# A change to a kernel

A Trainium2 kernel in raw Bass. Each change is traced through the code before it is run; then its result is given, and at the end why.

## The inputs

From the reference program:

~~~python
D_MODEL = 1024
BATCH = 1
SEQ = 512
DEPTH = 1
DEC_BATCH = 8
DEC_SEQ = 8
PAST_LEN = 1024
PAGE_SIZE = 128
N_HEADS = 16
N_KV_HEADS = 2
HEAD_DIM = 64
GROUP = N_HEADS // N_KV_HEADS
WINDOW = 128
ATTN_BLOCK = WINDOW
Q_W = N_HEADS * HEAD_DIM
KV_W = N_KV_HEADS * HEAD_DIM
CONV_DIM = D_MODEL
CONV_WIDTH = 3
IN_SPLITS = (
    Q_W,
    Q_W + KV_W,
    Q_W + 2 * KV_W,
    Q_W + 2 * KV_W + CONV_DIM,
    Q_W + 2 * KV_W + 2 * CONV_DIM,
    Q_W + 2 * KV_W + 3 * CONV_DIM,
    Q_W + 2 * KV_W + 3 * CONV_DIM + D_MODEL,
)
IN_COLS = Q_W + 2 * KV_W + 3 * CONV_DIM + 2 * D_MODEL
N_EXPERTS = 64
TOP_K = 6
N_GROUPS = 8
TOPK_GROUPS = 4
EXPERT_FF = 256
SHARED_FF = 256
ROUTED_SCALE = 2.5
MOE_BLOCK = 128
PLE_DIM = 256
LN_EPS = 1e-5
DN_ALPHA = (2 * DEPTH) ** 0.25
DN_BETA = (8 * DEPTH) ** -0.25
kernel_name = "hybrid_swa_sink_shortconv_moe_deepnorm_step"
~~~

The reference program's inputs, by name, type and shape:

~~~text
x_prompt: float32 [1, 512, 1024]
x_sample: float32 [8, 8, 1024]
p_prompt: float32 [1, 1, 512, 256]
p_sample: float32 [1, 8, 8, 256]
state_win_k: float32 [1, 8, 128, 2, 64]
state_win_v: float32 [1, 8, 128, 2, 64]
state_conv: float32 [1, 8, 2, 1024]
w_in: float32 [1, 1024, 6400]
attn_sinks: float32 [1, 16]
conv_w: float32 [1, 3, 1024]
w_attn_out: float32 [1, 1024, 1024]
w_conv_out: float32 [1, 1024, 1024]
w_o: float32 [1, 1024, 1024]
ln1_g: float32 [1, 1024]
ln1_b: float32 [1, 1024]
w_router: float32 [1, 1024, 64]
router_bias: float32 [1, 64]
w_e_gate: float32 [1, 64, 1024, 256]
w_e_up: float32 [1, 64, 1024, 256]
w_e_down: float32 [1, 64, 256, 1024]
w_s_gate: float32 [1, 1024, 256]
w_s_up: float32 [1, 1024, 256]
w_s_down: float32 [1, 256, 1024]
w_ple_gate: float32 [1, 1024, 1024]
w_ple_proj: float32 [1, 256, 1024]
ln2_g: float32 [1, 1024]
ln2_b: float32 [1, 1024]
~~~

## The kernel

This version passes the check below. Parts that the changes do not touch are left out, as marked.

~~~python
from contextlib import ExitStack
import numpy as np
import concourse.bass as bass
from concourse import mybir
F32 = mybir.dt.float32
F32R = mybir.dt.float32r
BF16 = mybir.dt.bfloat16
I32 = mybir.dt.int32
U32 = mybir.dt.uint32
ALU = mybir.AluOpType
ACT = mybir.ActivationFunctionType
AX = mybir.AxisListType
P = 128
D = 1024
KC = D // P
SEQ, NB_S, S_S = 512, 8, 8
NS = NB_S * S_S
T = SEQ + NS
HALF = T // 2
NT = (T + P - 1) // P
# ... lines 21 to 27 left out
NE, TOPK, NGRP, TOPG = 64, 6, 8, 4
FF = 256
ROUTED_SCALE = 2.5
ALPHA = 2 ** 0.25
LN_EPS = 1e-5
NPE = NE // 2
SLOT = 64
MAXPASS = NPE + T * TOPK // SLOT + 4
# ... lines 36 to 38 left out
COL_CC, COL_CH = COL_CB + D, COL_CB + 2 * D
COL_GA, COL_GC = COL_CB + 3 * D, COL_CB + 4 * D
# ... lines 41 to 48 stand in the diff
    ident = np.eye(P, dtype=np.float32)
# ... lines 50 to 77 left out
    def __init__(self, base, it=0, per=0):
# ... lines 79 to 82 left out
def decoder_step(nc, x_prompt, x_sample, p_prompt, p_sample, win_k, win_v, conv_state, w_in, sinks,
# ... lines 84 to 87 left out
    with ctx:
        base0 = (nc.sbuf_base + 31) // 32 * 32
        def at(name, shape, dt, off):
            return nc.alloc_sbuf_tensor_at(name, shape, dt, offset=base0 + off)
        def sem(name):
            return ctx.enter_context(nc.semaphore(name))
# ... lines 94 to 153 left out
        ds = sm("ds", [P, 2, 2], F32)
# ... lines 155 to 164 left out
        wj = sm("wj", [P, NT * TOPK], F32)
        tabx = sm("tabx", [P, MAXPASS], U32)
        tabs = sm("tabs", [P, MAXPASS], U32)
        tabw = sm("tabw", [P, MAXPASS], F32)
        n_pass = sm("n_pass", [1, NPE], I32)
        cum_pass = sm("cum_pass", [1, NPE], I32)
        half_all = sm("half_all", [1, 1], I32)
        stats = at("stats", [P, NT, 4, 6], F32, o_stats)
        proj = ctx.enter_context(nc.psum_tensor("proj", [P, 4, 512], F32))
        att = ctx.enter_context(nc.psum_tensor("att", [P, 4, 512], F32))
# ... lines 175 to 202 left out
        o_w2, o_w1, o_w0, o_x = 20480, 69632, 118784, 167936
        res = at("res", [P, NT, D], F32, o_a)
# ... lines 205 to 208 left out
        g1b1 = at("g1b1", [P, 2, D], F32, o_x + 16384)
        p_tok = at("p_tok", [P, NT, PLE], F32, o_x + 26624)
# ... lines 211 to 225 stand in the diff
        cc2 = at("cc2", [P, C2_W], F32, o_w1)
        rbias = at("rbias", [P, NE], F32, o_w1 + 2560)
# ... lines 228 to 231 left out
        iota64, iota128 = cc2[:, 2 * P:2 * P + 64], cc2[:, 2 * P + 64:3 * P + 64]
# ... lines 233 to 240 stand in the diff
        tab_b = at("tab_b", [P, 2, TPAIR, 2, MAXPASS], F32, o_w1 + 4096 + 8 * TPAIR * P)
        next_routing = [o_w1 + 11776]
# ... lines 243 to 247 left out
        scores = rsm("scores", [P, NT, NE], F32)
# ... lines 249 to 261 left out
        eidx = rsm("eidx", [P, NT, 8], U32)
# ... lines 263 to 272 stand in the diff
        base64 = rsm("base64", [P, NPE], F32)
        nmax = rsm("nmax", [P, NPE], F32)
        npass_i = rsm("npass_i", [P, NPE], I32)
        npass_f = rsm("npass_f", [P, NPE], F32)
        cums = [rsm(f"cums{i}", [P, NPE], F32) for i in range(2)]
        slot_j, col_j, code_j = (rsm(n, [P, NTK], F32) for n in ("slot_j", "col_j", "code_j"))
        ssum = rsm("ssum", [P, NT], F32)
# ... lines 280 to 287 left out
        def tile_bank(t):
            return proj[:, t, :] if t < 4 else att[:, 0, :]
# ... lines 290 to 296 stand in the diff
        ld_p, ld_pp, ld_res, ld_rt, ld_ln1, ld_ln2 = (sem(n) for n in ("ld_p", "ld_pp", "ld_res", "ld_rt", "ld_ln1", "ld_ln2"))
        passed = [sem(f"passed{i}") for i in range(5)]
        wo_ready, wo_read = sem("wo_ready"), sem("wo_read")
# ... lines 300 to 306 stand in the diff
        rt_ready, sc_ready, sel_ready, rank_ready, rank_read = (sem(n) for n in (
            "rt_ready", "sc_ready", "sel_ready", "rank_ready", "rank_read"))
        su_ready, ss_ready, hs_ready, hs_hd, hs_ld = (sem(n) for n in ("su_ready", "ss_ready", "hs_ready", "hs_hd", "hs_ld"))
        pw_in = [sem(f"pw_in{i}") for i in range(2)]
# ... lines 311 to 316 stand in the diff
        xtr, xt_a, xt_d = sem("xtr"), sem("xt_a"), sem("xt_d")
        gu_ready, sg_ready, h_ready, htr, ht_ready = (sem(n) for n in ("gu_ready", "sg_ready", "h_ready", "htr", "ht_ready"))
        y_mm, y_a, y_dv = sem("y_mm"), sem("y_a"), sem("y_dv")
# ... lines 320 to 325 left out
        QUADS = [(t, c) for t in range(NT) for c in range(2)]
        CHUNKS_AT = [(2, 0), (2, 0), (1, 0), (1, 1), (1, 0), (1, 1), (1, 0), (1, 1), (2, 0), (1, 0)]
        def ntok(t):
            return P if t < NT - 1 else NS
# ... lines 330 to 337 left out
        def split_hi(act, g, used=None, count=None):
            act.wait_ge(w_dma[g.par], (g.half + 1) * 32)
            if used is not None:
                act.wait_ge(used, count)
# ... lines 342 to 360 left out
        def pass_counts(e, p):
            return e.value_load(n_pass[0:1, bass.ds(p, 1)], min_val=1, max_val=T // SLOT)
        def half_passes(e):
            return e.value_load(half_all[0:1, 0:1], min_val=NPE // 2, max_val=MAXPASS // 2 - 1)
        @block.sync
        def _(sp):
# ... lines 367 to 404 left out
            sp.dma_start(p_tok[0:NS, NT - 1, :], p_sample[0].rearrange("b s n -> (b s) n")).then_inc(ld_p, 16)
# ... lines 406 to 409 left out
            sp.dma_start(res[:, 0:NT - 1, :], xp).then_inc(ld_res, 16)
            sp.dma_start(res[0:NS, NT - 1, :], xs).then_inc(ld_res, 16)
# ... lines 412 to 414 left out
            sp.dma_start(g1b1[:, 0, :], ln1_g[0].partition_broadcast(P)).then_inc(ld_ln1, 16)
            sp.dma_start(g1b1[:, 1, :], ln1_b[0].partition_broadcast(P)).then_inc(ld_ln1, 16)
# ... lines 417 to 420 left out
            sp.dma_start(rbias[:, :], router_bias[0].partition_broadcast(P)).then_inc(ld_rt, 16)
# ... lines 422 to 426 left out
            for t in range(NT):
                w = ntok(t)
# ... lines 429 to 436 stand in the diff
                src = w[0][bass.ds(p * 2 + e, 1)].rearrange("o (r c) n -> r (o c n)", c=c)
                sp.dma_start(w_exp[i][:, k, e, :], src).then_inc(w_exp_in[n], 16)
            def part_landed(p, n):
# ... lines 440 to 473 stand in the diff
                    part_landed(p, n)
                    load_part(p, i, n)
                sp.wait_ge(y_mm, done)
                past(nc.sync, 4)
# ... lines 478 to 488 stand in the diff
                dst = y_prompt[0, t * P:(t + 1) * P] if t < NT - 1 else y_sample.rearrange("b s n -> (b s) n")
                sp.dma_start(dst, res[0:w, t, :]).then_inc(y_out, 16)
            sp.wait_ge(y_out, NT * 16)
        @block.gpsimd
        def _(pool):
# ... lines 494 to 508 left out
            for i in range(2):
# ... lines 510 to 539 stand in the diff
            pool.wait_ge(x_zero, 1)
            def gather(k, i, n):
                nc.gpsimd.tensor_copy(gidx_col[i][:, :], tabx[:, bass.ds(k, 1)]).then_inc(idx_ready, 1)
                pool.wait_ge(idx_ready, n)
                past(nc.gpsimd, 3)
                pool.indirect_dma_start(out=xg[:, :, :].rearrange("p q c -> p (q c)"), out_offset=None, in_=x2_d[:, :],
# ... lines 546 to 552 stand in the diff
            k_half = half_passes(pool)
            with pool.Fori(0, k_half) as it:
                for i in range(2):
# ... lines 556 to 559 left out
                    nc.gpsimd.tensor_copy(sidx_col[i][:, :], tabs[:, bass.ds(k, 1)]).then_inc(idx_ready, 1)
# ... lines 561 to 564 left out
                    pool.wait_ge(y_a, k + 2)
                    pool.wait_ge(y_dv, k + 2)
                    past(nc.gpsimd, 3)
                    pool.indirect_dma_start(out=acc_d[:, :], out_offset=bass.IndirectOffsetOnAxis(ap=sidx_col[i][:, 0:1], axis=0),
                                            in_=ysb[:, i, :], in_offset=None, bounds_check=2 * T - 1, oob_is_err=False,
                                            compute_op=ALU.add).then_inc(scattered, 16)
# ... lines 571 to 574 left out
            pool.wait_ge(res_done, 1)
# ... lines 576 to 586 left out
        def _(act):
# ... lines 588 to 687 left out
            with act.Fori(0, 4) as it:
# ... lines 689 to 694 left out
                for i in range(2):
                    act.wait_ge(mg_ready, it * 2 + 2 + i)
                    nc.scalar.activation(row(merged_hi, it * 2 + i), prod[i][:, :], ACT.Copy).then_inc(mg_hi, 1)
# ... lines 698 to 700 left out
            nc.scalar.activation(pt_hi[:, :, SEQ:T], att[:, 3, 0:2 * NS].rearrange("p (c n) -> p c n", c=2),
                                 ACT.Copy).then_inc(p_hi, 1)
            act.wait_ge(mm_ready[1], G_WO)
            for j in range(3):
                split_hi(act, Step(G_WO + j + 1), wo_ready, j * NT + 1)
                if j == 0:
                    act.wait_ge(ld_pp, 16)
                    nc.scalar.activation(pp_hi[:, :, :], pp_raw[:, :, :], ACT.Copy).then_inc(pp_hi_done, 1)
            act.wait_ge(ld_rt, 48)
            nc.scalar.activation(rw_hi[:, :, :], rw_raw[:, :, :], ACT.Copy).then_inc(rw_h, 1)
# ... lines 711 to 716 left out
            for t in range(NT):
                w = ntok(t)
# ... lines 719 to 725 stand in the diff
                    act.wait_ge(x2_tr, n + 1)
                    nc.scalar.activation(xt_hi[:, 4 * c:4 * c + 4, t * P:t * P + w],
                                         proj[:, n % 4, :].rearrange("p (c n) -> p c n", c=4)[:, :, 0:w],
                                         ACT.Copy).then_inc(x2_hi, 1)
                if 1 <= t < 4:
# ... lines 731 to 738 stand in the diff
            logits = att[:, 3, 0:NT * NE].rearrange("p (t n) -> p t n", t=NT)
# ... lines 740 to 772 stand in the diff
                    act.wait_ge(htr, k + 1)
                    nc.scalar.activation(ht_e[:, :, :].rearrange("p c n -> p (c n)"), att[:, 1, 0:FF], ACT.Copy).then_inc(ht_ready, 1)
# ... lines 775 to 781 stand in the diff
        @block.tensor
        def _(pe):
# ... lines 784 to 930 left out
            def tile_products(g, t, x_hi_, x_lo_, out):
                w = ntok(t)
                whi, wlo = (m[:, g.par, :].rearrange("p (c n) -> p c n", c=KC) for m in (w_hi, w_lo))
# ... lines 934 to 938 left out
            def wide_products(whi, wlo, t, half, x_hi_, x_lo_, out):
                w = ntok(t)
                for c in range(2):
                    for n, (x, v) in enumerate(((x_hi_, whi), (x_hi_, wlo), (x_lo_, whi))):
                        last = nc.tensor.matmul(out, x[:, c, t * P:t * P + w], v[:, c, half * 512:(half + 1) * 512],
                                                start=(c == 0 and n == 0), stop=(c == 1 and n == 2))
                return last
# ... lines 946 to 1003 left out
            def shared_half(m, k, cs):
                whi, wlo = (v[k][:, :].rearrange("p (c n) -> p c n", c=KC) for v in (sw_hi, sw_lo))
# ... lines 1006 to 1012 left out
            pe.wait_ge(sw_lo_done, 2)
# ... lines 1014 to 1020 left out
            pe.wait_ge(hs_ready, 1)
# ... lines 1022 to 1036 left out
                last.then_inc(tb_used, 1)
# ... lines 1038 to 1048 stand in the diff
                    for n, (x, v) in enumerate(((xt_hi, whi), (xt_hi, wlo), (xt_lo, whi))):
# ... lines 1050 to 1085 stand in the diff
                gate_up = [w_exp[i][:, 0:2, e, :].rearrange("p k (c n) -> p c k n", c=KC) for e in range(2)]
                down = [w_exp[i][:, 2, e, :].rearrange("p (c n) -> p c n", c=2) for e in range(2)]
                n_of_pair = pass_counts(pe, p)
                for n in range(4):
                    pe.wait_ge(w_exp_in[n], p * 16 + 16)
                past(nc.tensor, 1)
                with pe.Fori(0, n_of_pair):
                    k = pe.snap(count, min_val=0, max_val=MAXPASS - 3)
                    pe.wait_ge(xt_a, k + 1)
                    pe.wait_ge(xt_d, k + 1)
                    for c in range(KC):
                        for e in range(2):
                            last = nc.tensor.matmul(att[e * SLOT:(e + 1) * SLOT, 0, :], xt[:, c, e * SLOT:(e + 1) * SLOT],
                                                    gate_up[e][:, c, :, :], start=(c == 0), stop=(c == KC - 1))
                    last.then_inc(gu_ready, 1)
                    turn(k + 1)
                    pe.wait_ge(h_ready, k + 1)
                    for c in range(2):
                        last = nc.tensor.transpose(att[:, 1, c * P:(c + 1) * P], h_e[:, c:FF:2], ident[:, :])
                    last.then_inc(htr, 1)
                    for n in range(4, 6):
                        pe.wait_ge(w_exp_in[n], p * 16 + 16)
                    pe.wait_ge(ht_ready, k + 1)
                    pe.wait_ge(y_a, k + 1)
                    pe.wait_ge(y_dv, k + 1)
                    for c in range(2):
                        for half in range(2):
                            for e in range(2):
                                last = nc.tensor.matmul(proj[e * SLOT:(e + 1) * SLOT, 2 + half, :],
                                                        ht_e[:, c, e * SLOT:(e + 1) * SLOT],
                                                        down[e][:, c, half * 512:(half + 1) * 512],
# ... lines 1117 to 1127 stand in the diff
                dve.wait_ge(x_hi, n + 1)
                w = ntok(t)
                nc.vector.tensor_tensor(h_lo[:, 4 * c:4 * c + 4, t * P:t * P + w],
                                        att[:, n % 4, :].rearrange("p (c n) -> p c n", c=4)[:, :, 0:w],
                                        h_hi[:, 4 * c:4 * c + 4, t * P:t * P + w].bitcast(F32),
                                        ALU.subtract).then_inc(x_lo, 1)
            dve.wait_ge(tr_conv, 1)
            nc.vector.tensor_copy(cst[:, :, :].rearrange("p c n -> p (c n)"), proj[:, 0, 0:P])
            nc.vector.tensor_copy(cw[:, :], proj[:, 0, P:P + 24]).then_inc(conv_ready, 1)
# ... lines 1137 to 1344 left out
            for j in range(2):
                split_lo(dve, Step(G_WO + j + 1))
                if j == 1:
                    dve.wait_ge(pp_hi_done, 1)
                    nc.vector.tensor_tensor(pp_lo[:, :, :], pp_raw[:, :, :], pp_hi[:, :, :].bitcast(F32),
                                            ALU.subtract).then_inc(pp_lo_done, 1)
                for t in range(NT):
# ... lines 1352 to 1354 left out
                    nc.vector.scalar_tensor_tensor(r, r, ALPHA, wo_out(t, j), ALU.mult, ALU.add).then_inc(wo_read, 1)
# ... lines 1356 to 1359 left out
            nc.vector.tensor_tensor(rw_lo[:, :, :], rw_raw[:, :, :], rw_hi[:, :, :].bitcast(F32),
                                    ALU.subtract).then_inc(rw_ready, 1)
            dve.wait_ge(ld_ln1, 32)
            for t in range(NT):
# ... lines 1364 to 1366 left out
                nc.vector.scalar_tensor_tensor(r, r, ALPHA, tile_bank(t)[0:w, :], ALU.mult, ALU.add).then_inc(wo_read, 1)
# ... lines 1368 to 1375 left out
            dve.wait_ge(std_ready, NT)
# ... lines 1377 to 1382 stand in the diff
            nc.vector.memset(scores[NS:P, NT - 1, :], 0.0)
# ... lines 1384 to 1428 left out
            with nc.allow_low_precision(reason="each sum is 0 or 1, exact in bfloat16"):
                nc.vector.reduce_sum(sel[:, :, :], hot[:, :, :].rearrange("p (t j) e -> p t e j", t=NT), AX.X).then_inc(sel_ready, 1)
            def shared_act(m):
                dve.wait_ge(ss_ready, m + 1)
                ps = (proj, att)[m]
                nc.vector.tensor_tensor(two(hs_f[:, m, :]), ps[:, 0:2, 0:HALF], two(hs_f[:, m, :]), ALU.mult)
                dve.drain()
                nc.vector.tensor_tensor(two(hs_f[:, m, :]), ps[:, 2:4, 0:HALF], two(hs_f[:, m, :]), ALU.mult).then_inc(hs_ready, 1)
            def pick(dst, per_expert):
                for t in range(NT):
                    js = slice(t * TOPK, (t + 1) * TOPK)
                    nc.vector.tensor_tensor(picked[:, js, :], hot[:, js, :],
                                            per_expert[:, t, :].unsqueeze(1).to_broadcast([P, TOPK, NE]), ALU.mult)
                dve.drain()
# ... lines 1443 to 1448 stand in the diff
            nc.vector.tensor_tensor(nmax[:, :], base64[:, :], proj[:, 1, 1:NE:2], ALU.max)
            dve.drain()
            nc.vector.tensor_scalar(npass_i[:, :], nmax[:, :], SLOT - 1.0, None, ALU.add)
            nc.vector.tensor_copy(rank_i[:, :, :].rearrange("p t e -> p (t e)"), proj[:, 0, 0:NT * NE]).then_inc(rank_read, 1)
# ... lines 1453 to 1457 left out
            cur = npass_f
            for s in range(5):
                nxt = cums[s % 2]
                nc.vector.tensor_copy(nxt[:, 0:1 << s], cur[:, 0:1 << s])
# ... lines 1462 to 1480 stand in the diff
            nc.vector.tensor_scalar(slot_map[:, :, :].bitcast(I32), rank_i[:, :, :], SLOT - 1, None, ALU.bitwise_and)
# ... lines 1482 to 1490 left out
            dve.drain()
# ... lines 1492 to 1500 stand in the diff
            nc.vector.tensor_scalar(col_j[:, :].bitcast(I32), code_i, 7, None, ALU.arith_shift_right)
            nc.vector.tensor_scalar(code_j[:, :].bitcast(I32), code_i, P - 1, None, ALU.bitwise_and)
# ... lines 1503 to 1526 stand in the diff
                    dve.wait_ge(tb_used, m - 1)
# ... lines 1528 to 1533 left out
                nc.vector.tensor_tensor(value, hit, val[:, js].unsqueeze(2).to_broadcast([P, TPAIR, MAXPASS]), ALU.mult)
# ... lines 1535 to 1540 stand in the diff
            nc.vector.tensor_tensor(tab_i[:, :], tab_e[:, :], proj[:, 1, 0:MAXPASS], ALU.add)
# ... lines 1542 to 1544 left out
            nc.vector.tensor_scalar(tabx[:, :], tab_s[:, :], -1.0, None, ALU.add)
# ... lines 1546 to 1566 stand in the diff
                    nc.vector.tensor_tensor(h_e[:, :], sg[:, :], att[:, 0, FF:2 * FF], ALU.mult).then_inc(h_ready, 1)
                    xt_half(k + 1)
# ... lines 1569 to 1575 stand in the diff
                    w = ntok(t)
# ... lines 1577 to 1581 left out
                if t >= 1:
                    dve.wait_ge(std_ready, NT + t)
                    normalise(t - 1, g2b2).then_inc(y_done, 1)
# ... lines 1585 to 1604 left out
~~~

## The check

Each version is built for the chip and then run in the instruction-level simulator with its race detector on. The run must end, and the outputs must be finite and agree with the reference within bounds. A version can fail by a data race, a semaphore race, a deadlock, NaN or inf, wrong values, a read of memory that it has not written, or a refusal by the build. The simulator fills memory that was never written with NaN and refuses most reads of bytes that still belong to an earlier tile. The race detector takes semaphore waits and drains, with what follows from them, as order. Queue order serves between TensorE's matmuls and transposes, except in the row-tile case below; on another engine it does not order a compute instruction's write after an earlier compute instruction's read, whatever the distance. It also counts as data races, when nothing orders them, two engines on one PSUM bank and 32-partition quadrant, reads included; two matmuls from different row tiles of one tiling mode into one bank and quadrant; and two Pool instructions in which different Q7 cores both read or both write the same 16 partitions, the cores being counted from each operand's start partition. A wait on an engine's compute instruction covers its earlier compute instructions. Most reads of SBUF or PSUM bytes last written under another tensor's name are refused, padding included.

## Change 1, to the kernel above

~~~diff
--- before.py
+++ after.py
@@ -41,8 +41,10 @@
 GW = 256
 G_Q, G_GA, G_AO, G_C, G_GC, G_WO, G_END = 1, 5, 9, 13, 25, 33, 37
 N_UNITS = NT * D // GW
-NBUF = 3
-NSIG = 3
+NSIG = 2
+BUF_OF = (0, 1, 0, 1, 0, 1, 0, 2)
+RING = (1, 0, 2)
+GATE_SLOT = (1, 0, 0, 0)
 TPAIR = 3
 def pack_constants():
     neg = -BIG
@@ -211,15 +213,14 @@
         pt_hi = at("pt_hi", [P, 2, T], F32R, o_x + 31744)
         pt_lo = at("pt_lo", [P, 2, T], F32R, o_x + 36352)
         zero_rows = at("zero_rows", [P, D], F32, o_x + 36352)
-        ppo_a = at("ppo_a", [P, 3, D], F32, o_w2 + 36864)
-        ppo_b = at("ppo_b", [P, 2, D], F32, o_w1 + 32768)
-        sig_g = at("sig_g", [P, NSIG, GW], F32, o_w1 + 40960)
+        ppo = [at(f"ppo{i}", [P, NT, 512], F32, o) for i, o in enumerate((o_w1 + 32768, o_w2 + 36864))]
+        sig_g = at("sig_g", [P, NSIG, GW], F32, o_w2 + 47104)
         sw_raw = [at(f"sw_raw{i}", [P, KC * FF], F32, o_w0 + 16384 * i + 8192) for i in range(3)]
         sw_lo = [at(f"sw_lo{i}", [P, KC * FF], F32R, o_w0 + 16384 * i + 8192) for i in range(3)]
         sw_hi = [at(f"sw_hi{i}", [P, KC * FF], F32R, o_w0 + 16384 * i) for i in range(3)]
-        hs_f = at("hs_f", [P, 2, T], F32, o_w1 + 44032)
-        hs_lo = at("hs_lo", [P, 2, T], F32R, o_w1 + 44032)
-        hs_hi = at("hs_hi", [P, 2, T], F32R, o_x + 32768)
+        hs_f = at("hs_f", [P, 2, T], F32, o_w1 + 43008)
+        hs_lo = at("hs_lo", [P, 2, T], F32R, o_w1 + 43008)
+        hs_hi = at("hs_hi", [P, 2, T], F32R, o_x + 16384)
         pg_raw = [at(f"pg_raw{i}", [P, KC * GW], F32, o_x + 16384 * i) for i in range(2)]
         pg_lo = [at(f"pg_lo{i}", [P, KC * GW], F32R, o_x + 16384 * i) for i in range(2)]
         pg_hi = [at(f"pg_hi{i}", [P, KC * GW], F32R, o_x + 16384 * i + 8192) for i in range(2)]
@@ -233,8 +234,9 @@
         iota_pass = cc2[:, 3 * P + 64:3 * P + 64 + MAXPASS]
         side, val = cc2[:, 3 * P + 64 + MAXPASS:3 * P + 128 + MAXPASS], cc2[:, 3 * P + 128 + MAXPASS:C2_W - 1]
         sum_row = cc2[:, C2_W - 1:C2_W]
-        def ppo(t):
-            return ppo_a[:, t, :] if t < 3 else ppo_b[:, t - 3, :]
+        def ppo_of(u):
+            j, t = u // NT, u % NT
+            return ppo[j // 2][0:ntok(t), t, j % 2 * GW:(j % 2 + 1) * GW]
         NTK = NT * TOPK
         picked = at("picked", [P, NTK, NE], F32, o_w1 + 4096)
         tab_a = at("tab_a", [P, 2, TPAIR, P], F32, o_w1 + 4096)
@@ -263,10 +265,10 @@
         eidx_f = rsm("eidx_f", [P, NT, TOPK], F32)
         xg = at("xg", [P, P, KC], F32, o_x + 32768)
         xt = at("xt", [P, KC, P], F32, o_x + 36864)
-        ysb = at("ysb", [P, 2, D], F32, o_x)
-        sg, h_e = (at(n, [P, FF], F32, o_x + 8192 + 1024 * i) for i, n in enumerate(("sg", "h_e")))
-        ht_e = at("ht_e", [P, 2, P], F32, o_x + 10240)
-        g2b2 = at("g2b2", [P, 2, D], F32, o_x + 16384)
+        ysb = at("ysb", [P, 2, D], F32, o_x + 16384)
+        sg, h_e = (at(n, [P, FF], F32, o_x + 24576 + 1024 * i) for i, n in enumerate(("sg", "h_e")))
+        ht_e = at("ht_e", [P, 2, P], F32, o_x + 26624)
+        g2b2 = at("g2b2", [P, 2, D], F32, o_x)
         w_exp = [at(f"w_exp{i}", [P, 3, 2, KC * FF], F32, o) for i, o in enumerate((o_w0, o_w1, o_w2))]
         tri_b = rsm("tri_b", [P, P], BF16)
         ones_b = rsm("ones_b", [P, P], BF16)
@@ -290,7 +292,7 @@
         def sd_bank(n):
             return att[:, n % 4, :]
         def gate_bank(u):
-            return proj[:, 2 + u % 2, 0:GW]
+            return proj[:, 2 + u % 2, 0:GW] if u < 2 * NT else att[:, 2 + u % 2, 0:GW]
         def wo_out(t, j):
             c0 = GW if j == 3 else 0
             return tile_bank(t)[0:ntok(t), c0:c0 + GW]
@@ -300,7 +302,7 @@
         p_tr, p_hi, p_lo = sem("p_tr"), sem("p_hi"), sem("p_lo")
         pp_hi_done, pp_lo_done, pp_mm, pp_read = (sem(n) for n in ("pp_hi_done", "pp_lo_done", "pp_mm", "pp_read"))
         sw_in = [sem(f"sw_in{i}") for i in range(3)]
-        sw_hi_done, sw_lo_done = sem("sw_hi_done"), sem("sw_lo_done")
+        sw_hi_done, sw_lo_done, sd_lo_done = sem("sw_hi_done"), sem("sw_lo_done"), sem("sd_lo_done")
         lt_mm, lt_ready = sem("lt_mm"), sem("lt_ready")
         std_ready, var_ready, x2_ready, x2_out = (sem(n) for n in ("std_ready", "var_ready", "x2_ready", "x2_out"))
         x2_tr, x2_hi, x2_lo, rw_h, rw_ready = (sem(n) for n in ("x2_tr", "x2_hi", "x2_lo", "rw_h", "rw_ready"))
@@ -311,6 +313,7 @@
         pw_hi, pw_lo_pool, pw_lo_dve = sem("pw_hi"), sem("pw_lo_pool"), sem("pw_lo_dve")
         u_ready, u_sig, u_mul = sem("u_ready"), sem("u_sig"), sem("u_mul")
         tb_ready, tb_used, routed, res_done = (sem(n) for n in ("tb_ready", "tb_used", "routed", "res_done"))
+        ppo_added = sem("ppo_added")
         sd_ready, sd_read = sem("sd_ready"), sem("sd_read")
         x_zero, gathered, scattered, idx_ready = (sem(n) for n in ("x_zero", "gathered", "scattered", "idx_ready"))
         w_exp_in = [sem(f"w_exp_in{i}") for i in range(6)]
@@ -429,8 +432,9 @@
                 sp.wait_ge(x2_ready, t + 1)
                 sp.dma_start(x2_d[t * P:t * P + w, :], res[0:w, t, :]).then_inc(x2_out, 16)
             def load_gate(j):
-                sp.dma_start(pg_raw[j % 2][:, :].rearrange("p (c n) -> p c n", c=KC),
-                             w_pg[0].rearrange("(c p) n -> p c n", p=P)[:, :, j * GW:(j + 1) * GW]).then_inc(pw_in[j % 2], 16)
+                i = GATE_SLOT[j]
+                sp.dma_start(pg_raw[i][:, :].rearrange("p (c n) -> p c n", c=KC),
+                             w_pg[0].rearrange("(c p) n -> p c n", p=P)[:, :, j * GW:(j + 1) * GW]).then_inc(pw_in[i], 16)
             def load_part(p, i, n):
                 k, e = ((0, 0), (1, 0), (0, 1), (1, 1), (2, 0), (2, 1))[n]
                 w, c = ((w_eg, KC), (w_eu, KC), (w_ed, 2))[k]
@@ -440,34 +444,27 @@
                 sp.wait_ge(w_exp_in[n], p * 16)
                 if not isinstance(p, int):
                     past(nc.sync, 4)
+            load_gate(0)
             sp.wait_ge(pp_mm, 2 * NT)
             load_gate(1)
-            load_gate(0)
             sp.wait_ge(su_ready, 2)
             for n in range(4):
                 load_part(0, 0, n)
-            sp.wait_ge(u_ready, NT)
+            sp.wait_ge(routed, 1)
+            for n in range(4):
+                part_landed(1, n)
+                load_part(1, 1, n)
+            sp.wait_ge(u_ready, 2 * NT)
             load_gate(2)
             sp.wait_ge(sd_ready, 2 * NT)
             for n in range(4, 6):
                 load_part(0, 0, n)
-            sp.wait_ge(u_ready, 2 * NT)
-            load_gate(3)
-            sp.wait_ge(routed, 1)
-            for n in range(4):
+            sp.wait_ge(ppo_added, 1)
+            for n in range(4, 6):
                 part_landed(1, n)
                 load_part(1, 1, n)
-            sp.wait_ge(u_ready, 4 * NT)
-            for n in range(4):
-                part_landed(2, n)
-                load_part(2, 2, n)
-            sp.wait_ge(res_done, 1)
-            for p in range(1, 3):
-                for n in range(4, 6):
-                    part_landed(p, n)
-                    load_part(p, p, n)
-            def next_pair(p, i):
-                done = sp.value_load(cum_pass[0:1, bass.ds(p - NBUF, 1)], min_val=1, max_val=MAXPASS - 1)
+            def next_pair(p, i, before):
+                done = sp.value_load(cum_pass[0:1, bass.ds(before, 1)], min_val=1, max_val=MAXPASS - 1)
                 sp.wait_ge(gu_ready, done)
                 past(nc.sync, 4)
                 for n in range(4):
@@ -478,11 +475,19 @@
                 for n in range(4, 6):
                     part_landed(p, n)
                     load_part(p, i, n)
-            with sp.Fori(0, (NPE - NBUF) // NBUF) as it:
-                for i in range(NBUF):
-                    next_pair(it * NBUF + (NBUF + i), i)
-            for p in range(NPE // NBUF * NBUF, NPE):
-                next_pair(p, p % NBUF)
+            for p in range(2, 7):
+                next_pair(p, BUF_OF[p], p - 2)
+                if p == 4:
+                    sp.wait_ge(u_ready, 3 * NT)
+                    load_gate(3)
+            sp.wait_ge(u_ready, 4 * NT)
+            sp.wait_ge(res_done, 1)
+            for n in range(6):
+                part_landed(7, n)
+                load_part(7, BUF_OF[7], n)
+            with sp.Fori(0, (NPE - 8) // 3) as it:
+                for i in range(3):
+                    next_pair(it * 3 + (8 + i), RING[i], it * 3 + (5 + i))
             for t in range(NT):
                 w = ntok(t)
                 sp.wait_ge(y_done, t + 1)
@@ -510,30 +515,24 @@
                 pool.dma_start(acc_d[i * T:i * T + SEQ, :].rearrange("(t p) n -> p t n", p=P),
                                zero_rows[:, :].unsqueeze(1).to_broadcast([P, NT - 1, D])).then_inc(acc_zero, 16)
                 pool.dma_start(acc_d[i * T + SEQ:(i + 1) * T, :], zero_rows[0:NS, :]).then_inc(scattered, 16)
-            for i in range(3):
+            for i in range(2):
                 pool.wait_ge(sw_hi_done, i + 1)
                 nc.gpsimd.tensor_tensor(sw_lo[i][:, :], sw_raw[i][:, :], sw_hi[i][:, :].bitcast(F32),
                                         ALU.subtract).then_inc(sw_lo_done, 1)
-            def gate_low(j):
-                pool.wait_ge(pw_hi, j + 1)
-                nc.gpsimd.tensor_tensor(pg_lo[j % 2][:, :], pg_raw[j % 2][:, :], pg_hi[j % 2][:, :].bitcast(F32),
-                                        ALU.subtract).then_inc(pw_lo_pool, 1)
             def ple_product(u):
-                j, t = u // NT, u % NT
-                w = ntok(t)
-                o = ppo(t)[0:w, j * GW:(j + 1) * GW]
+                o = ppo_of(u)
+                w = ntok(u % NT)
                 pool.wait_ge(u_sig, u + 1)
                 nc.gpsimd.tensor_tensor(o, o, sig_g[0:w, u % NSIG, :], ALU.mult).then_inc(u_mul, 1)
-            gate_low(0)
-            gate_low(1)
-            for u in range(NT):
-                ple_product(u)
-            gate_low(2)
+            pool.wait_ge(pw_hi, 1)
+            i = GATE_SLOT[0]
+            nc.gpsimd.tensor_tensor(pg_lo[i][:, :], pg_raw[i][:, :], pg_hi[i][:, :].bitcast(F32),
+                                    ALU.subtract).then_inc(pw_lo_pool, 1)
             pool.wait_ge(acc_zero, 32)
             pool.wait_ge(scattered, 32)
-            pool.wait_ge(sd_ready, 2 * NT)
+            pool.wait_ge(pp_mm, 2 * NT)
             nc.gpsimd.memset(xg[:, :, :], 0.0).then_inc(x_zero, 1)
-            for u in range(NT, 3 * NT - 2):
+            for u in range(2 * NT - 2):
                 ple_product(u)
             pool.wait_ge(routed, 1)
             pool.wait_ge(x2_out, 16 * NT)
@@ -546,7 +545,7 @@
                                         in_offset=bass.IndirectOffsetOnAxis(ap=gidx_col[i][:, 0:1], axis=0),
                                         bounds_check=T - 1, oob_is_err=False).then_inc(gathered, 16)
             gather(0, 0, 1)
-            for u in range(3 * NT - 2, N_UNITS):
+            for u in range(2 * NT - 2, 2 * NT):
                 ple_product(u)
             pool.wait_ge(xtr, 1)
             gather(1, 1, 2)
@@ -719,7 +718,7 @@
                 for c in range(2):
                     n = 2 * t + c
                     act.wait_ge(pp_mm, n + 1)
-                    nc.scalar.activation(ppo(t)[0:w, c * 512:(c + 1) * 512], att[0:w, 1 + n % 3, :],
+                    nc.scalar.activation(ppo[c][0:w, t, :], att[0:w, 1 + n % 3, :],
                                          ACT.Copy).then_inc(pp_read, 1)
                 for c in range(2):
                     n = 2 * t + c
@@ -731,8 +730,11 @@
                     act.wait_ge(sw_in[t - 1], 16)
                     nc.scalar.activation(sw_hi[t - 1][:, :], sw_raw[t - 1][:, :], ACT.Copy).then_inc(sw_hi_done, 1)
             def gate_hi(j):
-                act.wait_ge(pw_in[j % 2], 16 * (j // 2 + 1))
-                nc.scalar.activation(pg_hi[j % 2][:, :], pg_raw[j % 2][:, :], ACT.Copy).then_inc(pw_hi, 1)
+                i = GATE_SLOT[j]
+                act.wait_ge(pw_in[i], 16 * max(j, 1))
+                nc.scalar.activation(pg_hi[i][:, :], pg_raw[i][:, :], ACT.Copy).then_inc(pw_hi, 1)
+            gate_hi(0)
+            gate_hi(1)
             act.wait_ge(lt_mm, 1)
             nc.scalar.activation(two(lt[:, :]), proj[0:NE, 0:2, 0:HALF], ACT.Copy).then_inc(lt_ready, 1)
             act.wait_ge(rt_ready, 1)
@@ -740,33 +742,32 @@
             nc.scalar.activation(scores[:, 0:NT - 1, :], logits[:, 0:NT - 1, :], ACT.Sigmoid)
             nc.scalar.activation(scores[0:NS, NT - 1, :], logits[0:NS, NT - 1, :], ACT.Sigmoid).then_inc(sc_ready, 1)
             for m in range(2):
-                gate_hi(m)
                 act.wait_ge(su_ready, m + 1)
                 nc.scalar.activation(two(hs_f[:, m, :]), (proj, att)[m][:, 0:2, 0:HALF], ACT.Sigmoid).then_inc(ss_ready, 1)
             def xt_half(k):
                 act.wait_ge(xtr, k + 1)
                 nc.scalar.activation(xt[:, 0:4, :].rearrange("p c n -> p (c n)"), proj[:, 0, :], ACT.Copy).then_inc(xt_a, 1)
-            for u in range(N_UNITS):
+            def gate_sigmoid(u):
                 w = ntok(u % NT)
-                if u == 2:
-                    act.wait_ge(hs_ready, 2)
-                    nc.scalar.activation(hs_hi[:, :, :], hs_f[:, :, :], ACT.Copy).then_inc(hs_hd, 1)
-                if u == NT:
-                    gate_hi(2)
-                if u == 2 * NT + 1:
-                    gate_hi(3)
-                if u == 3 * NT + 3:
-                    xt_half(0)
                 act.wait_ge(u_ready, u + 1)
                 if u >= NSIG:
                     act.wait_ge(u_mul, u - NSIG + 1)
                 nc.scalar.activation(sig_g[0:w, u % NSIG, :], gate_bank(u)[0:w, :], ACT.Sigmoid).then_inc(u_sig, 1)
-            for i, g in enumerate((ln2_g, ln2_b)):
-                act.dma_start(g2b2[:, i, :], g[0].partition_broadcast(P)).then_inc(ld_ln2, 16)
+            for u in range(2 * NT):
+                if u == NT + 2:
+                    act.wait_ge(hs_ready, 2)
+                    act.wait_ge(u_ready, NT)
+                    nc.scalar.activation(hs_hi[:, :, :], hs_f[:, :, :], ACT.Copy).then_inc(hs_hd, 1)
+                gate_sigmoid(u)
+            xt_half(0)
             act.wait_ge(routed, 1)
-            with act.Fori(0, half_passes(act)) as it:
-                for i in range(2):
-                    k = it * 2 + i
+            count, odd = (act.alloc_register(n) for n in ("pass_count_a", "pass_odd_a"))
+            act.reg_mov(count, 0)
+            act.reg_mov(odd, 0)
+            def passes(p):
+                with act.Fori(0, pass_counts(act, p)):
+                    k = act.snap(count, min_val=0, max_val=MAXPASS - 3)
+                    side_of = act.snap(odd, min_val=0, max_val=1)
                     act.wait_ge(gu_ready, k + 1)
                     nc.scalar.activation(sg[:, :], att[:, 0, 0:FF], ACT.Sigmoid).then_inc(sg_ready, 1)
                     xt_half(k + 1)
@@ -775,7 +776,22 @@
                     act.wait_ge(y_mm, k + 1)
                     act.wait_ge(y_free, k + 1)
                     past(nc.scalar, 0)
-                    nc.scalar.activation(ysb[:, i, 0:512], proj[:, 2, :], ACT.Copy, scale=tabw[:, bass.ds(k, 1)]).then_inc(y_a, 1)
+                    nc.scalar.activation(ysb[:, bass.ds(side_of, 1), 0:512].rearrange("p o n -> p (o n)"), proj[:, 2, :],
+                                         ACT.Copy, scale=tabw[:, bass.ds(k, 1)]).then_inc(y_a, 1)
+                    act.reg_add(count, count, 1)
+                    act.reg_mul(odd, odd, -1)
+                    act.reg_add(odd, odd, 1)
+            for p in range(5):
+                passes(p)
+                if p in (0, 3):
+                    gate_hi(2 + p // 3)
+                if p in (2, 4):
+                    for u in range((1 + p // 2) * NT, (2 + p // 2) * NT):
+                        gate_sigmoid(u)
+            for i, g in enumerate((ln2_g, ln2_b)):
+                act.dma_start(g2b2[:, i, :], g[0].partition_broadcast(P)).then_inc(ld_ln2, 16)
+            with act.Fori(0, NPE - 5) as it:
+                passes(it + 5)
             for t in range(NT):
                 act.wait_ge(var_ready, NT + t + 1)
                 root(t)
@@ -1038,11 +1054,12 @@
             def gate_unit(u):
                 j, t = u // NT, u % NT
                 w = ntok(t)
-                if t == 0 and j < 3:
-                    pe.wait_ge(pw_lo_pool, j + 1)
-                if t == 0 and j == 3:
-                    pe.wait_ge(pw_lo_dve, 1)
-                whi, wlo = (m[j % 2][:, :].rearrange("p (c n) -> p c n", c=KC) for m in (pg_hi, pg_lo))
+                if t == 0:
+                    if j == 0:
+                        pe.wait_ge(pw_lo_pool, 1)
+                    else:
+                        pe.wait_ge(pw_lo_dve, j)
+                whi, wlo = (m[GATE_SLOT[j]][:, :].rearrange("p (c n) -> p c n", c=KC) for m in (pg_hi, pg_lo))
                 if u >= 2:
                     pe.wait_ge(u_sig, u - 1)
                 for c in range(KC):
@@ -1050,36 +1067,32 @@
                         last = nc.tensor.matmul(gate_bank(u)[0:w, :], x[:, c, t * P:t * P + w], v[:, c, :],
                                                 start=(c == 0 and n == 0), stop=(c == KC - 1 and n == 2))
                 last.then_inc(u_ready, 1)
-            for u in range(NT):
-                gate_unit(u)
-            pe.wait_ge(sw_lo_done, 3)
-            pe.wait_ge(hs_ld, 1)
-            sd_w = [v[2][:, :].rearrange("p (c n) -> p c n", c=2) for v in (sw_hi, sw_lo)]
-            for n, (t, c) in enumerate(QUADS):
-                w = ntok(t)
-                if n >= 4:
-                    pe.wait_ge(sd_read, n - 3)
-                wide_products(*sd_w, t, c, hs_hi, hs_lo, sd_bank(n)[0:w, :]).then_inc(sd_ready, 1)
             def turn(k):
                 pe.wait_ge(gathered, k * 16 + 16)
                 for c in range(KC):
                     last = nc.tensor.transpose(proj[:, c // 4, c % 4 * P:(c % 4 + 1) * P], xg[:, :, c], ident[:, :])
                 last.then_inc(xtr, 1)
-            gate_unit(NT)
-            gate_unit(NT + 1)
+            gate_unit(0)
+            gate_unit(1)
             pe.wait_ge(rank_read, 1)
             for i in range(NTK // TPAIR // 2):
                 table_products(2 * i)
                 table_products(2 * i + 1)
-                gate_unit(NT + 2 + i)
-            for u in range(2 * NT + 2, 3 * NT + 3):
+                gate_unit(2 + i)
+            for u in range(7, 2 * NT):
                 gate_unit(u)
+            pe.wait_ge(sd_lo_done, 1)
+            pe.wait_ge(hs_ld, 1)
+            sd_w = [v[2][:, :].rearrange("p (c n) -> p c n", c=2) for v in (sw_hi, sw_lo)]
+            for n, (t, c) in enumerate(QUADS):
+                w = ntok(t)
+                if n >= 4:
+                    pe.wait_ge(sd_read, n - 3)
+                wide_products(*sd_w, t, c, hs_hi, hs_lo, sd_bank(n)[0:w, :]).then_inc(sd_ready, 1)
             pe.wait_ge(routed, 1)
             turn(0)
-            for u in range(3 * NT + 3, N_UNITS):
-                gate_unit(u)
             pe.wait_ge(sd_read, 2 * NT)
-            pe.wait_ge(u_sig, N_UNITS)
+            pe.wait_ge(u_sig, 2 * NT)
             count = pe.alloc_register("pass_count")
             pe.reg_mov(count, 0)
             def pair(p, i):
@@ -1117,11 +1130,14 @@
                                                         start=(c == 0), stop=(c == 1))
                     last.then_inc(y_mm, 1)
                     pe.reg_add(count, count, 1)
-            with pe.Fori(0, NPE // NBUF) as it:
-                for i in range(NBUF):
-                    pair(it * NBUF + i, i)
-            for p in range(NPE // NBUF * NBUF, NPE):
-                pair(p, p % NBUF)
+            for p in range(8):
+                pair(p, BUF_OF[p])
+                if p in (2, 4):
+                    for u in range((1 + p // 2) * NT, (2 + p // 2) * NT):
+                        gate_unit(u)
+            with pe.Fori(0, (NPE - 8) // 3) as it:
+                for i in range(3):
+                    pair(it * 3 + (8 + i), RING[i])
         @block.vector
         def _(dve):
             for n, (t, c) in enumerate(QUADS):
@@ -1377,6 +1393,15 @@
             normalise(NT - 1, g1b1).then_inc(x2_ready, 1)
             for t in range(NT):
                 transposed_low(t)
+            def gate_lo(j):
+                i = GATE_SLOT[j]
+                dve.wait_ge(pw_hi, j + 1)
+                nc.vector.tensor_tensor(pg_lo[i][:, :], pg_raw[i][:, :], pg_hi[i][:, :].bitcast(F32),
+                                        ALU.subtract).then_inc(pw_lo_dve, 1)
+            dve.wait_ge(sw_hi_done, 3)
+            nc.vector.tensor_tensor(sw_lo[2][:, :], sw_raw[2][:, :], sw_hi[2][:, :].bitcast(F32),
+                                    ALU.subtract).then_inc(sd_lo_done, 1)
+            gate_lo(1)
             dve.wait_ge(rt_ready, 1)
             nc.vector.tensor_copy(tri_b[:, :], tri)
             nc.vector.tensor_copy(ones_b[:, :], ones)
@@ -1443,6 +1468,18 @@
                 nc.vector.reduce_sum(dst, picked[:, :, :], AX.X)
                 dve.drain()
             shared_act(0)
+            pick(wj[:, :], scores)
+            wj3 = wj[:, :].rearrange("p (t j) -> p t j", t=NT)
+            nc.vector.reduce_sum(ssum[:, :], wj3, AX.X)
+            dve.drain()
+            nc.vector.memset(ssum[NS:P, NT - 1:NT], 1.0)
+            dve.drain()
+            nc.vector.reciprocal(ssum[:, :], ssum[:, :])
+            dve.drain()
+            nc.vector.tensor_tensor(wj3, wj3, ssum[:, :].unsqueeze(2).to_broadcast([P, NT, TOPK]), ALU.mult)
+            dve.drain()
+            nc.vector.tensor_scalar(wj[:, :], wj[:, :], ROUTED_SCALE, None, ALU.mult)
+            dve.drain()
             dve.wait_ge(rank_ready, 1)
             nc.vector.tensor_copy(base64[:, :], proj[:, 1, 0:NE:2])
             dve.drain()
@@ -1462,19 +1499,6 @@
                 nc.vector.tensor_tensor(nxt[:, 1 << s:], cur[:, 1 << s:], cur[:, 0:NPE - (1 << s)], ALU.add)
                 dve.drain()
                 cur = nxt
-            nc.vector.tensor_copy(npass_i[:, :], cur[:, :])
-            dve.drain()
-            nc.vector.tensor_scalar(npass_i[:, :], npass_i[:, :], 1, None, ALU.bitwise_and)
-            dve.drain()
-            nc.vector.tensor_copy(nmax[:, :], npass_i[:, :])
-            dve.drain()
-            nc.vector.tensor_copy(n_pass[:, 0:NPE - 1], npass_f[0:1, 0:NPE - 1])
-            nc.vector.tensor_tensor(n_pass[:, NPE - 1:NPE], npass_f[0:1, NPE - 1:NPE], nmax[0:1, NPE - 1:NPE], ALU.add)
-            nc.vector.tensor_copy(cum_pass[:, 0:NPE - 1], cur[0:1, 0:NPE - 1])
-            nc.vector.tensor_tensor(nmax[0:1, 0:1], cur[0:1, NPE - 1:NPE], nmax[0:1, NPE - 1:NPE], ALU.add)
-            dve.drain()
-            nc.vector.tensor_copy(cum_pass[:, NPE - 1:NPE], nmax[0:1, 0:1])
-            nc.vector.tensor_scalar(half_all[:, :], nmax[0:1, 0:1], 0.5, None, ALU.mult)
             nc.vector.tensor_tensor(base64[:, :], cur[:, :], npass_f[:, :], ALU.subtract)
             col_i = col_map[:, :, :].bitcast(I32)
             nc.vector.tensor_scalar(col_i, rank_i[:, :, :], 6, None, ALU.arith_shift_right)
@@ -1492,9 +1516,6 @@
             nc.vector.scalar_tensor_tensor(col_map[:, :, :], col_map[:, :, :], float(P), slot_map[:, :, :], ALU.mult, ALU.add)
             dve.drain()
             pick(code_j[:, :], col_map)
-            shared_act(1)
-            dve.wait_ge(hs_hd, 1)
-            nc.vector.tensor_tensor(hs_lo[:, :, :], hs_f[:, :, :], hs_hi[:, :, :].bitcast(F32), ALU.subtract).then_inc(hs_ld, 1)
             code_i = slot_j[:, :].bitcast(I32)
             nc.vector.tensor_copy(code_i, code_j[:, :])
             dve.drain()
@@ -1503,24 +1524,7 @@
             dve.drain()
             nc.vector.tensor_copy(col_j[:, :], col_j[:, :].bitcast(I32))
             nc.vector.tensor_copy(slot_j[:, :], code_j[:, :].bitcast(I32))
-            pick(wj[:, :], scores)
-            wj3 = wj[:, :].rearrange("p (t j) -> p t j", t=NT)
-            nc.vector.reduce_sum(ssum[:, :], wj3, AX.X)
-            dve.drain()
-            nc.vector.memset(ssum[NS:P, NT - 1:NT], 1.0)
-            dve.drain()
-            nc.vector.reciprocal(ssum[:, :], ssum[:, :])
-            dve.drain()
-            nc.vector.tensor_tensor(wj3, wj3, ssum[:, :].unsqueeze(2).to_broadcast([P, NT, TOPK]), ALU.mult)
-            dve.drain()
-            nc.vector.tensor_scalar(wj[:, :], wj[:, :], ROUTED_SCALE, None, ALU.mult)
-            dve.drain()
-            dve.wait_ge(x2_out, 16 * NT)
-            for n, (t, c) in enumerate(QUADS):
-                w = ntok(t)
-                r = res[0:w, t, c * 512:(c + 1) * 512]
-                dve.wait_ge(sd_ready, n + 1)
-                nc.vector.scalar_tensor_tensor(r, r, ALPHA, sd_bank(n)[0:w, :], ALU.mult, ALU.add).then_inc(sd_read, 1)
+            dve.drain()
             for m in range(NTK // TPAIR):
                 js, r = slice(m * TPAIR, (m + 1) * TPAIR), m % 2
                 if m >= 2:
@@ -1535,6 +1539,20 @@
                 dve.drain()
                 nc.vector.tensor_tensor(hit, hit, wj[:, js].unsqueeze(2).to_broadcast([P, TPAIR, MAXPASS]),
                                         ALU.mult).then_inc(tb_ready, 1)
+            shared_act(1)
+            nc.vector.tensor_copy(npass_i[:, :], cur[:, :])
+            dve.drain()
+            nc.vector.tensor_scalar(npass_i[:, :], npass_i[:, :], 1, None, ALU.bitwise_and)
+            dve.drain()
+            nc.vector.tensor_copy(nmax[:, :], npass_i[:, :])
+            dve.drain()
+            nc.vector.tensor_copy(n_pass[:, 0:NPE - 1], npass_f[0:1, 0:NPE - 1])
+            nc.vector.tensor_tensor(n_pass[:, NPE - 1:NPE], npass_f[0:1, NPE - 1:NPE], nmax[0:1, NPE - 1:NPE], ALU.add)
+            nc.vector.tensor_copy(cum_pass[:, 0:NPE - 1], cur[0:1, 0:NPE - 1])
+            nc.vector.tensor_tensor(nmax[0:1, 0:1], cur[0:1, NPE - 1:NPE], nmax[0:1, NPE - 1:NPE], ALU.add)
+            dve.drain()
+            nc.vector.tensor_copy(cum_pass[:, NPE - 1:NPE], nmax[0:1, 0:1])
+            nc.vector.tensor_scalar(half_all[:, :], nmax[0:1, 0:1], 0.5, None, ALU.mult)
             dve.wait_ge(tb_used, NTK // TPAIR)
             nc.vector.tensor_scalar(tab_e[:, :], proj[:, 1, 0:MAXPASS], 0.0, PAD_V, ALU.is_equal, ALU.mult)
             dve.drain()
@@ -1546,21 +1564,31 @@
             nc.vector.tensor_scalar(tabs[:, :], tab_s[:, :], sum_row, -1.0, ALU.add, ALU.add)
             nc.vector.tensor_copy(tabw[:, :], proj[:, 1, MAXPASS:2 * MAXPASS])
             dve.drain().then_inc(routed, 1)
-            dve.wait_ge(pw_hi, 4)
-            nc.vector.tensor_tensor(pg_lo[1][:, :], pg_raw[1][:, :], pg_hi[1][:, :].bitcast(F32),
-                                    ALU.subtract).then_inc(pw_lo_dve, 1)
+            dve.wait_ge(hs_hd, 1)
+            nc.vector.tensor_tensor(hs_lo[:, :, :], hs_f[:, :, :], hs_hi[:, :, :].bitcast(F32), ALU.subtract).then_inc(hs_ld, 1)
+            dve.wait_ge(x2_out, 16 * NT)
+            for n, (t, c) in enumerate(QUADS):
+                w = ntok(t)
+                r = res[0:w, t, c * 512:(c + 1) * 512]
+                dve.wait_ge(sd_ready, n + 1)
+                nc.vector.scalar_tensor_tensor(r, r, ALPHA, sd_bank(n)[0:w, :], ALU.mult, ALU.add).then_inc(sd_read, 1)
+            dve.wait_ge(u_mul, 2 * NT)
+            dve.drain()
+            for t in range(NT):
+                r = res[0:ntok(t), t, 0:512]
+                last = nc.vector.tensor_tensor(r, r, ppo[0][0:ntok(t), t, :], ALU.add)
+            last.then_inc(ppo_added, 1)
             def xt_half(k):
                 dve.wait_ge(xtr, k + 1)
                 nc.vector.tensor_copy(xt[:, 4:8, :].rearrange("p c n -> p (c n)"), proj[:, 1, :]).then_inc(xt_d, 1)
             xt_half(0)
-            dve.wait_ge(u_mul, N_UNITS)
-            for t in range(NT):
-                w = ntok(t)
-                last = nc.vector.tensor_tensor(res[0:w, t, :], res[0:w, t, :], ppo(t)[0:w, :], ALU.add)
-            last.then_inc(res_done, 1)
-            with dve.Fori(0, half_passes(dve)) as it:
-                for i in range(2):
-                    k = it * 2 + i
+            count, odd = (dve.alloc_register(n) for n in ("pass_count_v", "pass_odd_v"))
+            dve.reg_mov(count, 0)
+            dve.reg_mov(odd, 0)
+            def passes(p):
+                with dve.Fori(0, pass_counts(dve, p)):
+                    k = dve.snap(count, min_val=0, max_val=MAXPASS - 3)
+                    side_of = dve.snap(odd, min_val=0, max_val=1)
                     dve.wait_ge(sg_ready, k + 1)
                     nc.vector.tensor_tensor(sg[:, :], sg[:, :], att[:, 0, 0:FF], ALU.mult)
                     dve.drain()
@@ -1569,7 +1597,29 @@
                     dve.wait_ge(y_mm, k + 1)
                     dve.wait_ge(y_free, k + 1)
                     past(nc.vector, 2)
-                    nc.vector.tensor_scalar(ysb[:, i, 512:D], proj[:, 3, :], tabw[:, bass.ds(k, 1)], None, ALU.mult).then_inc(y_dv, 1)
+                    nc.vector.tensor_scalar(ysb[:, bass.ds(side_of, 1), 512:D].rearrange("p o n -> p (o n)"), proj[:, 3, :],
+                                            tabw[:, bass.ds(k, 1)], None, ALU.mult).then_inc(y_dv, 1)
+                    dve.reg_add(count, count, 1)
+                    dve.reg_mul(odd, odd, -1)
+                    dve.reg_add(odd, odd, 1)
+            def ple_add(u):
+                j, t = u // NT, u % NT
+                w = ntok(t)
+                r = res[0:w, t, j * GW:(j + 1) * GW]
+                dve.wait_ge(u_sig, u + 1)
+                nc.vector.tensor_tensor(ppo_of(u), ppo_of(u), sig_g[0:w, u % NSIG, :], ALU.mult).then_inc(u_mul, 1)
+                dve.drain()
+                return nc.vector.tensor_tensor(r, r, ppo_of(u), ALU.add)
+            for p in range(5):
+                passes(p)
+                if p in (0, 3):
+                    gate_lo(2 + p // 3)
+                if p in (2, 4):
+                    for u in range((1 + p // 2) * NT, (2 + p // 2) * NT):
+                        last = ple_add(u)
+            last.then_inc(res_done, 1)
+            with dve.Fori(0, NPE - 5) as it:
+                passes(it + 5)
             dve.wait_ge(ld_ln2, 32)
             for t in range(NT + 1):
                 if t < NT:
~~~

### Trace

1. Hunks in order.
 - Constants: `NSIG` 3→2, `NBUF` replaced by `BUF_OF`, `RING`, `GATE_SLOT`.
 - Layout: `ppo` becomes two halves, and `sig_g`, `hs_f`, `hs_hi`, `ysb`, `sg`, `h_e`, `ht_e`, `g2b2` move.
 - `gate_bank` uses att 2/3 from u=10. `sd_lo_done` and `ppo_added` are new.
 - sync: new load order and ring.
 - Pool: only `sw_lo[0:2]`, gate 0's low part and products 0..9.
 - ACT: early `gate_hi`, units split, per-pair pass loops with registers.
 - PE: units 0..9 first, then shared down, then units 10..19 after pairs 2 and 4.
 - DVE: takes `sw_lo[2]` and `gate_lo`, `wj` earlier, `shared_act(1)` after the tables, `ple_add`, per-pair loops.

2. Layout in bytes. `ppo[0]` is 5*512*4 = 10240, so o_w1+32768..43008. `hs_f` is 4608 and ends at 47616. `ppo[1]` is o_w2+36864..47104 and `sig_g` 2048 ends at 49152. Both fit in a 49152-byte buffer. `picked` ends at o_w1+11776, where routing starts. No overlap among these.

3. Does the earlier write of `ppo[0][.., 0, ..]` at o_w1+32768 (formerly from t=3) meet something live? The earlier phase's placements are left out. `cc2` and `rbias` already sit in o_w1 before that ACT loop (`ld_rt`, 48), so the buffer is at least partly released. It stays a residual risk.

4. Gate slot 1. `load_gate(0)` writes o_x+16384..24576, exactly `g1b1`, and no longer waits for `pp_mm`. The preceding sync loop waits `x2_ready` up to NT, the fifth increment coming from `normalise(NT - 1, g1b1)`. A wait covers the earlier DVE work, so the last read of `g1b1` is over. `pg_hi[1]` is o_x+24576..32768 over `p_tok` and the head of `pt_hi`. `gate_hi(0)` follows ACT waits to `pp_mm` 10, so the PE has read `pt_hi`. The 2048 bytes at 24576..26624 have no printed owner, and this ACT write now precedes the `lt_mm` wait; the owner is in omitted lines.

5. Slot 0: gate 1 loads after `pp_mm` 10, gate 2 after `u_ready` 10, gate 3 after `u_ready` 15. `gate_hi` waits `16 * max(j, 1)`: gate 0 gives 16 on `pw_in[1]`, gates 1, 2, 3 give 16, 32, 48 on `pw_in[0]`. These match the loads. `gate_lo` increments give 1, 2, 3, as the PE waits. `g2b2` lands on slot 0 only after ACT has waited `u_ready` 20.

6. `hs_hi` at o_x+16384..20992 lies on gate 0's low/raw bytes. ACT does `act.wait_ge(u_ready, NT)`, and units 0..4 are then finished. `ysb` and `sg` on the same slot first change after `y_mm` 1 or `gu_ready` 1, which follow the shared-down matmuls on the PE. `xg` needs `pt_hi`, `pt_lo` and `zero_rows` dead: Pool waits `acc_zero` 32, `scattered` 32 and `pp_mm` 10.

7. Can the routing phase lock? ACT stops before unit 7 for `hs_ready` 2, which DVE gives after all tables. DVE's table m=9 needs `tb_used` 8. The PE runs tables 0..9 with units 2..6; unit 6 needs `u_sig` 5. ACT reaches unit 6 with `u_mul` 5, which Pool supplies. Table 9 is therefore reached, DVE passes `tb_used` 10, and `shared_act(1)` runs earlier still. Then unit 9 needs `u_sig` 8 and ACT unit 9 needs `u_mul` 8, exactly Pool's first eight products before `routed`. No cycle.

8. Does delaying `shared_act(1)` leave att banks exposed? It reads att 0..3. Units below 10 use proj 2/3, the rank and table results proj 0/1. The first later att writer is the shared down, behind `hs_ld`, which follows `shared_act(1)` on DVE. Units 10+ use att 2/3 after `sd_read` 10, beside passes on att 0/1: different banks, so no collision.

9. `u_mul` has two incrementers. Pool gives 1..10; DVE waits `u_mul` 10 before its first, and continues 11..20. ACT unit 12 waits 11, which only DVE's product 10 supplies, while it overwrites `sig_g` slot 0. Ordered.

10. Weight buffers. Pair 0 parts 0..3 fill o_w0's first 32768 bytes after `su_ready` 2; parts 4, 5 cover `sw_*[2]` after `sd_ready` 10. Pair 1 parts 0..3 cover the routing bytes after `routed`; its parts 4, 5 cover `ppo[0]` and `hs_lo` after `ppo_added`, which DVE raises after all `sd_ready`. Pairs 2..6 wait for pair p-2. Pair 7 takes o_w2 after `u_ready` 20 and `res_done`. Pairs 8, 9, 10 use buffers 1, 0, 2, last used by 5, 6, 7: `before` = 5, 6, 7. The last trip, it=7, gives pairs 29, 30, 31, waiting for 26, 27, 28.

11. Late cycles: unit 10 needs `gate_lo(2)`, which needs `gate_hi(2)` and the load issued before pair 2's load. All engines place units 10..14 after pair 2. `load_gate(3)` needs `u_ready` 15 and follows pair 4's load, so pairs 3 and 4 have weights; units 15..19 then need gate 3 only. Pairs 5 and 6 load on pairs 3 and 4. Pair 7 waits `res_done`, which DVE gives after units 15..19. All advance.

12. DVE reordering. `pick(wj, scores)` follows `shared_act(0)`, whose inner drain closes earlier work on `hot` and `picked`; every `pick` ends in a drain. The added drain after `col_j` and `slot_j` covers the tables' reads. `cur`, `npass_f` and `nmax` have no printed writer between the old place of the `n_pass` block and its delayed one, and drains stand before `routed`. `ple_add` drains between product and add; `res` was drained before the `ppo[0]` adds.

13. Pass loops. `odd` goes 0, 1 (0*-1+1), 0 (1*-1+1), so it equals k mod 2. The total is made even by the last pair's extra pass, matching Pool's `i`. `n_pass` sums to twice `half_all`, so the gather and scatter counts agree. The dynamic slices on `ysb` stay one row of 512. Operands are legal: Pool touches SBUF only. Whether `reg_mul` and the extra value loads fit the builder's registers is not printed.

14. Nothing printed fails. The riskiest visible new access is `load_gate(0)` over `g1b1`, closed by `sp.wait_ge(x2_ready, t + 1)` at t=4. What remains are unseen placements (o_x+24576, o_w1+32768), which would show as a data race. The forecast is a pass.

Verdict before the run: it passes the check (chance of passing: 75 in 100).

### Result

The version passed the check. It also gave the right result on a Trainium2 chip.

## Why change 1 passed

A near version failed with a data race:

~~~text
RaceCondition: Single-core race (core 0)
READ(col_j_201) without proper synchronization with prior op WRITE(col_j_201) which is DVE instruction #766, but this READ is only synchronized with DVE instructions through #765.
Prior Instruction I-7743 : DVE TensorCopy out=[dt.float32@col_j_201_set:[[30, 128], [1, 30]]] in=[dt.int32@col_j_201_set:[[30, 128], [1, 30]]] 
Current Instruction I-7745 : DVE TensorTensor out=[dt.float32@tab_b_165_set+90:[[1080, 128], [180, 3], [1, 90]]] in=[dt.float32@cc2_157_set+448:[[633, 128], [0, 3], [1, 90]], dt.float32@col_j_201_set:[[30, 128], [1, 3], [0, 90]]] op=AluOpType.is_equal 
~~~

From that version to this one:

~~~diff
--- before.py
+++ after.py
@@ -1525,4 +1525,5 @@
             nc.vector.tensor_copy(col_j[:, :], col_j[:, :].bitcast(I32))
             nc.vector.tensor_copy(slot_j[:, :], code_j[:, :].bitcast(I32))
+            dve.drain()
             for m in range(NTK // TPAIR):
                 js, r = slice(m * TPAIR, (m + 1) * TPAIR), m % 2
~~~

The likeliest break is on the Vector queue, between `nc.vector.tensor_copy(col_j[:, :], col_j[:, :].bitcast(I32))` and the first table comparison that reads `col_j`. Before the change, `pick(wj[:, :], scores)` stood there, and its own `dve.drain()` calls, with those of the `wj` block behind it, also separated the copies of `col_j` and `slot_j` from the table loop. The change moves that block up, behind `shared_act(0)`, so those drains leave with it. The added `dve.drain()` before `for m in range(NTK // TPAIR):` puts the order back.

The near version lacks only that line. Its message pairs the `TensorCopy` that writes `col_j_201` (I-7743) with the `TensorTensor` `is_equal` that reads it and writes `tab_b_165` (I-7745), and says the read is ordered only through #765, while the write is #766.

The rule comes from the check's text: semaphore waits and drains count as order. The Trainium skill's page on the Vector engine agrees that its automatic pipeline flush does not make a same-engine read-after-write safe. That page also measured that one intervening operation removes the stale read. By the ids, the `slot_j` copy likely stands between the pair, so harm on the chip from the near version is unclear and was not run.

The trace in hindsight. The forecast was right. Step 12 decided it, by naming the added drain after `col_j` and `slot_j` as what covers the tables' reads. It did not say that the moved `pick(wj[:, :], scores)` took the earlier drains with it, and step 14 named `load_gate(0)` over `g1b1` as the riskiest access instead. Steps 3 and 4 rested on left-out owners at o_w1+32768 and o_x+24576, and step 13 left the register fit open. The simulator pass shows no race there in this version, and the build accepted the registers.

To carry over. When a block of Vector instructions is moved away from between a write and a later read on the same engine, check whether its drains were also ordering that pair, and find the drain or wait that orders it now.
